# A change to a kernel

A Trainium2 kernel in Tile for eight cores. Each change is traced through the code before it is run; then its result is given, and at the end why.

## The inputs

From the reference program:

~~~python
D_MODEL = 1024
BATCH = 1
SEQ = 256
DEPTH = 2
N_MIXERS = 2
HEAD_DIM = 64
N_MIX_HEADS = 12
W_MIX = N_MIX_HEADS * HEAD_DIM
N_MEM_HEADS = 4
W_MEM = N_MEM_HEADS * HEAD_DIM
N_MEM = 256
GMLP_CHUNK = 128
MOBA_BLOCK = 256
MOBA_TOPK = 3
MOBA_Q_BLOCK = 64
D_FF = int(math.ceil(8 * D_MODEL / 3 / 256) * 256)
ALPHA = (2.0 * DEPTH) ** 0.25
BETA = (8.0 * DEPTH) ** -0.25
LN_EPS = 1e-5
kernel_name = "hybrid_gmlp_moba_memxattn_deepnorm"
_drawn_inputs = setup_float32
def setup_float32(seed: int = 0) -> dict:
    key = jax.random.key(0)
    ks = jax.random.split(key, 16)
    n_a = (DEPTH + 1) // 2
    n_b = DEPTH // 2
    D = D_MODEL
    nrm = jax.random.normal
    f32 = jnp.float32
    return {
        "x": nrm(ks[0], (BATCH, SEQ, D), f32),
        "mem": nrm(ks[1], (BATCH, N_MEM, D), f32),
        "a_w_in": nrm(ks[2], (n_a, D, 2 * W_MIX + W_MEM), f32) * D ** -0.5,
        "a_ln_v_g": 1.0 + 0.02 * nrm(ks[3], (n_a, W_MIX), f32),
        "a_ln_v_b": 0.02 * nrm(ks[4], (n_a, W_MIX), f32),
        "a_w_s": nrm(ks[5], (n_a, N_MIX_HEADS, GMLP_CHUNK, GMLP_CHUNK), f32) * GMLP_CHUNK ** -0.5,
        "a_b_s": 1.0 + 0.1 * nrm(ks[6], (n_a, N_MIX_HEADS, GMLP_CHUNK), f32),
        "b_w_in": nrm(ks[7], (n_b, D, 3 * W_MIX + W_MEM), f32) * D ** -0.5,
        "w_mem_kv": nrm(ks[8], (DEPTH, D, 2 * W_MEM), f32) * D ** -0.5,
        "w_mix_out": nrm(ks[9], (DEPTH, W_MIX + W_MEM, D), f32) * (W_MIX + W_MEM) ** -0.5 * BETA,
        "ln_mix_g": 1.0 + 0.02 * nrm(ks[10], (DEPTH, D), f32),
        "ln_mix_b": 0.02 * nrm(ks[11], (DEPTH, D), f32),
        "w_ffn_in": nrm(ks[12], (DEPTH, D, 2 * D_FF), f32) * D ** -0.5,
        "w_ffn_out": nrm(ks[13], (DEPTH, D_FF, D), f32) * D_FF ** -0.5 * BETA,
        "ln_ffn_g": 1.0 + 0.02 * nrm(ks[14], (DEPTH, D), f32),
        "ln_ffn_b": 0.02 * nrm(ks[15], (DEPTH, D), f32),
    }
def setup_float32(seed=0):
    import zlib
    import numpy as np
    out = dict(_drawn_inputs(seed))
    spreads = {}
    factors = {'a_ln_v_g': 99.127, 'a_ln_v_b': 97.308, 'a_b_s': 9.893, 'mem': 3.043, 'w_mem_kv': 2.908}
    for name, (base, spread) in spreads.items():
        noise = np.random.default_rng([zlib.crc32(name.encode()), seed]).standard_normal(out[name].shape)
        drawn = base * np.exp(spread * noise) if base else spread * noise
        out[name] = __import__('jax').numpy.asarray(drawn.astype(out[name].dtype))
    for name, factor in factors.items():
        out[name] = (out[name] * factor).astype(out[name].dtype)
    return out
def setup_inputs():
    return {k: jnp.asarray(v).astype(jnp.bfloat16) for k, v in setup_float32(0).items()}
~~~

## The kernel

This version passes the check below. Parts that the changes do not touch are left out, as marked.

~~~python
import concourse.bass as bass
from concourse import mybir
BF = mybir.dt.bfloat16
HF = mybir.dt.float16
F32 = mybir.dt.float32
I32 = mybir.dt.int32
AF = mybir.ActivationFunctionType
OP = mybir.AluOpType
AX = mybir.AxisListType
D = 1024
KT = 8
W_MIX = 768
D_FF = 2816
FF = 352
ALPHA = 4.0 ** 0.25
EPS = 1e-5
BIG = -1.0e30
FT = [(0, 128), (128, 128), (256, 96)]
def input_shard_spec():
    return {"w_ffn_out": (None, ("core_a", "core_b", "hbm"), None)}
ENG = mybir.EngineType
ORDER = """
tA tM0 tM1 vA cg:2 kq:2 m0:2 tB m0:2 vB u0:1 m0:1 kq:* sg0:2 mv m0:1 sg0:2 u0:1 m0:1 sg0:1 m0:1 sg0:1 u0:1 cg:1 sg0:1 m0:1
sg0:1 u0:1 sg0:* g0:1 m1:2 g0:2 m1:1 g0:1 m1:1 sg1:2 m1:1 u1:1 sg1:2 m1:1 u1:1 sg1:1 m1:1 sg1:1 u1:1 m1:1 sg1:1 m1:1 sg1:1 u1:1 sg1:* g1:*
lp:* ms:* c0:1
lA0:2 c0:* lA0:4 fA0:2 lB0:1 lA0:3 lB0:1 lA0:* fA0:2 lB0:1 fA0:2 lB0:3 fA0:1 lB0:2 fA0:1 fB0:2 lB0:2 fA0:1 lB0:* fA0:*
fB0:7 mk:* fB0:* lA1:6 cb:* aA:2 lB1:1 lA1:3 lB1:1 lA1:* aA:2 lB1:2 lB1:2 aA:1 lB1:1 aA:1 lB1:1 aA:1 lB1:1 aA:1 lB1:1 aA:1 lB1:1 aA:1 lB1:* aA:*
aB:4 aB:1 lA2:2 aB:1 lA2:1 aB:1 lA2:1 aB:1 lA2:2 aB:1 lA2:2 aB:1 lA2:2 aB:1 lA2:* fA1:2 aB:2 fA1:1 aB:1 fA1:1 aB:* fA1:2 c1:*
lB2:2 fA1:1 lB2:3 fA1:2 lB2:3 fA1:* fB1:2 lB2:* fB1:4 lA3:3 fB1:1 lA3:2 fB1:1 lA3:2 fB1:* lA3:* lB3:*
"""
def advance(g, n):
    for _ in range(n):
        if next(g, StopIteration) is StopIteration:
            return
def drain(g):
    for _ in g:
        pass
def kernel(tc, ins, outs):
    nc = tc.nc
    with tc.sbuf_pool(name="const", bufs=1) as cp, tc.sbuf_pool(name="wts", bufs=1) as wp, \
            tc.sbuf_pool(name="act", bufs=1) as ap, tc.sbuf_pool(name="tmp", bufs=2) as tp, \
            tc.psum_pool(name="psA", bufs=4) as pA, tc.psum_pool(name="psO", bufs=2) as pO, \
            tc.psum_pool(name="psY", bufs=2) as pY, \
            tc.manual_schedule(engines={ENG.PE, ENG.DVE, ENG.Activation, ENG.Pool, ENG.SP}):
        body(tc, nc, ins, outs[0], cp, wp, ap, tp, pA, pO, pY)
def body(tc, nc, ins, out, cp, wp, ap, tp, pA, pO, pY):
    groups = [list(range(8))]
    sp, act, V, g, mm = nc.sync, nc.scalar, nc.vector, nc.gpsimd, nc.tensor.matmul
    def wk(ap_):
        return ap_.rearrange("(k p) c -> p k c", p=128)
    def copy_act(o, i, scale=1.0):
        return act.activation(o, i, AF.Copy, scale=scale)
    def bankA(dt=F32, cols=512):
        return pA.tile([128, cols], dt, name="a")
    xT = ap.tile([128, KT, 256], BF, name="xT")
    memT = ap.tile([128, KT, 256], BF, name="memT")
    xP = ap.tile([128, 2, D], BF, name="xP")
    memP = ap.tile([128, 2, D], BF, name="memP")
    sp.dma_start(out=xP[:, 0, :], in_=ins["x"][0][0:128, :])
    for h in range(2):
        sp.dma_start(out=memP[:, h, :], in_=ins["mem"][0][h * 128:h * 128 + 128, :])
    pq = act.partition_id()
    hq = pq // 2
    idn = cp.tile([128, 128], BF, name="idn")
    idh = cp.tile([128, 128], HF, name="idh")
    onesf = cp.tile([128, 128], BF, name="ones")
    onesm = cp.tile([128, 128], BF, name="onesm")
    mskQ = cp.tile([128, 128], BF, name="mskQ")
    mskK = cp.tile([128, 128], BF, name="mskK")
    tril = cp.tile([128, 128], BF, name="tril")
    sel = cp.tile([128, 16], BF, name="sel")
    V.memset(onesf[:], 1.0)
    V.memset(onesm[:], 1.0 / D)
    V.memset(mskQ[:], 0.0)
    V.memset(mskK[:], 0.0)
    g.affine_select(out=idn[:], in_=onesf[:], compare_op=OP.is_equal, fill=0.0, base=0, pattern=[[-1, 128]], channel_multiplier=1)
    g.affine_select(out=tril[:], in_=onesf[:], compare_op=OP.is_ge, fill=0.0, base=0, pattern=[[1, 128]], channel_multiplier=-1)
    warm = cp.tile([128, 2], F32, name="warm")
    pid = sp.partition_id()
    pa = g.partition_id()
    pv = V.partition_id()
    hp = pid // 2
    ha = pa // 2
    a_in = wk(ins["a_w_in"][0])
    b_in = wk(ins["b_w_in"][0])
    Wv0 = wp.tile([128, KT, 96], BF, name="Wv0")
    Wu0 = wp.tile([128, KT, 96], BF, name="Wu0")
    Wq0 = wp.tile([128, KT, 64], BF, name="Wq0")
    Wkm = [wp.tile([128, KT, 64], BF, name=f"Wkm{l}") for l in range(2)]
    Wvm = [wp.tile([128, KT, 32], BF, name=f"Wvm{l}") for l in range(2)]
    ws = wp.tile([128, 2, 128], BF, name="ws")
    bs = wp.tile([1, 2, 128], BF, name="bs")
    lvg = wp.tile([1, 96], BF, name="lvg")
    lvbB = wp.tile([128, 96], BF, name="lvbB")
    prow = wp.tile([64, 128], BF, name="prow")
    Wmo = [wp.tile([128, D], BF, name=f"Wmo{l}") for l in range(2)]
    Wg = [wp.tile([128, KT, FF], BF, name=f"Wfg{l}") for l in range(2)]
    Wu = [wp.tile([128, KT, FF], BF, name=f"Wfu{l}") for l in range(2)]
    Wo = [wp.tile([128, 3, D], BF, name=f"Wo{l}") for l in range(2)]
    Wq1 = wp.tile([128, KT, 128], BF, name="Wq1")
    Wqm1 = wp.tile([128, KT, 64], BF, name="Wqm1")
    Wk1 = wp.tile([128, KT, 128], BF, name="Wk1")
    Wv1 = wp.tile([128, KT, 96], BF, name="Wv1")
    wkv = [wk(ins["w_mem_kv"][l]) for l in range(2)]
# ... lines 105 to 108 left out
    sp.dma_start(out=xP[:, 1, :], in_=ins["x"][0][128:256, :])
    sp.dma_start(out=Wu0[:, :, 0:64], in_=a_in[:, :, bass.ds(pid * 64, 64)])
    sp.dma_start(out=Wu0[:, :, 64:96], in_=a_in[:, :, bass.ds(pid * 32 + 512, 32)])
    sp.dma_start(out=Wvm[0][:], in_=wkv[0][:, :, bass.ds(pid * 32 + 256, 32)])
    sp.dma_start(out=lvg[:, 0:64], in_=ins["a_ln_v_g"][:, bass.ds(pid * 64, 64)])
    sp.dma_start(out=lvg[:, 64:96], in_=ins["a_ln_v_g"][:, bass.ds(pid * 32 + 512, 32)])
    sp.dma_start(out=lvbB[:, 0:64], in_=ins["a_ln_v_b"][:, bass.ds(pid * 64, 64)].to_broadcast([128, 64]))
    sp.dma_start(out=lvbB[:, 64:96], in_=ins["a_ln_v_b"][:, bass.ds(pid * 32 + 512, 32)].to_broadcast([128, 32]))
    def load_mo(l):
        w = ins["w_mix_out"][l]
        return [sp.dma_start(out=Wmo[l][0:64, :], in_=w[bass.ds(pid * 64, 64), :]),
                sp.dma_start(out=Wmo[l][64:96, :], in_=w[bass.ds(pid * 32 + 512, 32), :]),
                sp.dma_start(out=Wmo[l][96:128, :], in_=w[bass.ds(pid * 32 + 768, 32), :])]
    def load_fi(l, k0):
        w = wk(ins["w_ffn_in"][l])
        return [sp.dma_start(out=Wg[l][:, k0:k0 + 4, :], in_=w[:, k0:k0 + 4, bass.ds(pid * FF, FF)]),
                sp.dma_start(out=Wu[l][:, k0:k0 + 4, :], in_=w[:, k0:k0 + 4, bass.ds(pid * FF + D_FF, FF)])]
    def load_fo(l):
        w2 = ins["w_ffn_out"][l]
        return [sp.dma_start(out=Wo[l][0:rn, i, :], in_=w2[r0:r0 + rn, :]) for i, (r0, rn) in enumerate(FT)]
    load_mo(0)
    load_fi(0, 0)
    for i, nm in enumerate(["ln_mix_g", "ln_mix_b", "ln_ffn_g", "ln_ffn_b"]):
        sp.dma_start(out=prow[16 * i:16 * i + 16, :], in_=ins[nm].rearrange("l (k p) -> (l k) p", p=128))
    load_fi(0, 4)
    load_fo(0)
    later = [
        lambda: [sp.dma_start(out=Wkm[1][:], in_=wkv[1][:, :, bass.ds(hp * 64, 64)]),
                 sp.dma_start(out=Wvm[1][:], in_=wkv[1][:, :, bass.ds(pid * 32 + 256, 32)])],
        lambda: [sp.dma_start(out=Wqm1[:], in_=b_in[:, :, bass.ds(hp * 64 + 2304, 64)]),
                 sp.dma_start(out=Wq1[:, :, 0:64], in_=b_in[:, :, bass.ds(pid * 64, 64)])],
        lambda: [sp.dma_start(out=Wq1[:, :, 64:128], in_=b_in[:, :, bass.ds(hp * 64 + 512, 64)]),
                 sp.dma_start(out=Wk1[:, :, 0:64], in_=b_in[:, :, bass.ds(pid * 64 + 768, 64)])],
        lambda: [sp.dma_start(out=Wk1[:, :, 64:128], in_=b_in[:, :, bass.ds(hp * 64 + 1280, 64)]),
                 sp.dma_start(out=Wv1[:, :, 0:64], in_=b_in[:, :, bass.ds(pid * 64 + 1536, 64)]),
                 sp.dma_start(out=Wv1[:, :, 64:96], in_=b_in[:, :, bass.ds(pid * 32 + 2048, 32)])],
        lambda: load_mo(1),
        lambda: load_fi(1, 0),
        lambda: load_fi(1, 4),
        lambda: load_fo(1),
    ]
    def release(after):
        if later:
            for d in later.pop(0)():
                tc.add_manual_dep(d.ins, after.ins.name, mybir.DependencyInfo(mybir.DependencyClass.Sync, mybir.DependencyReason.DATA), reason="weights behind the exchange")
    g.dma_start(out=ws[:, 0, :], in_=ins["a_w_s"][0][bass.ds(pa, 1)].rearrange("g t s -> (g t) s"))
    g.dma_start(out=ws[:, 1, :], in_=ins["a_w_s"][0][bass.ds(ha + 8, 1)].rearrange("g t s -> (g t) s"))
    g.dma_start(out=bs[:, 0, :], in_=ins["a_b_s"][0][bass.ds(pa, 1), :])
    g.dma_start(out=bs[:, 1, :], in_=ins["a_b_s"][0][bass.ds(ha + 8, 1), :])
    Vx = ap.tile([128, 2, 4, 33], BF, name="Vx")
    Vmx = ap.tile([128, 2, 2, 33], BF, name="Vmx")
    V.memset(Vx[:], 1.0)
    V.memset(Vmx[:], 1.0)
    act.activation(warm[:, 0:1], onesf[:, 0:1], AF.Gelu_apprx_tanh)
    cpart = cp.tile([128, 2], F32, name="cpart")
    V.tensor_copy(idh[:], idn[:])
    with nc.allow_low_precision("0/1 selector"):
        V.tensor_reduce(out=sel[:], in_=idn[:].rearrange("p (r q) -> p q r", r=8), axis=AX.X, op=OP.add)
    V.tensor_copy(cpart[:, 0:1], idn[:, 0:1])
    V.tensor_scalar(out=cpart[:, 1:2], in0=idn[:, 1:2], scalar1=0.140625, scalar2=None, op0=OP.mult)
    prm = cp.tile([128, 4, 2, 8], F32, name="prm")
    galpha = cp.tile([128, 4, 2, 8], F32, name="galpha")
    gbt = cp.tile([128, 2, 2, 8, 2], HF, name="gbt")
    gsc = cp.tile([128, 4, 2, 8], F32, name="gsc")
    st_own = [ap.tile([128, 2], F32, name=f"st_own{h}") for h in range(2)]
    st_all = [ap.tile([128, 8, 2], F32, name=f"st_all{h}") for h in range(2)]
    NST = 4
    pb = [[ap.tile([128, D], BF, name=f"pb{s}{h}") for h in range(2)] for s in range(NST)]
    rc = [[ap.tile([128, D], BF, name=f"rc{s}{h}") for h in range(2)] for s in range(NST)]
    xs = [[ap.tile([128, 8, 16], HF, name=f"xs{s}{h}") for h in range(2)] for s in range(NST)]
    xg = [[ap.tile([128, 8, 8, 16], HF, name=f"xg{s}{h}") for h in range(2)] for s in range(NST - 1)]
    fin = [ap.tile([128, D], BF, name=f"fin{h}") for h in range(2)]
    xa = [[ap.tile([128, 8, 16], HF, name=f"xa{s}{h}") for h in range(2)] for s in range(NST)]
    sto = [[ap.tile([128, 24], F32, name=f"sto{s}{h}") for h in range(2)] for s in range(NST - 1)]
    sta = [[ap.tile([128, 8, 24], F32, name=f"sta{s}{h}") for h in range(2)] for s in range(NST - 1)]
    for r in sto:
        for t in r:
            V.memset(t[:], 0.0)
    shared = [st_all[0][:], st_all[1][:], fin[0][:], fin[1][:]] + [t[:] for l in (rc, xg, sta) for r in l for t in r]
    with tc.collective(replica_groups=groups, shared_outs=shared, sems=2 + 5 * NST - 2 + NST - 1 + 1) as cc:
        sems = list(cc.sems)
        def gather(dst, src, pat, rearr=False):
            s = sems.pop(0)
            kw = dict(rearrange=pat) if rearr else dict(repeat=pat)
            inc = cc.remote_dma_broadcast_einops(dst, src, remote_sem=s, **kw)
            cc.wait_inc(s, inc, acquire=[dst])
        def rsqrt_gen(v, shape, tag, res, dst=None):
            y0 = tp.tile(shape, I32, name="y0" + tag)
            V.tensor_scalar(out=y0[:], in0=v.bitcast(I32), scalar1=-0.5, scalar2=float(0x5F3759DF), op0=OP.mult, op1=OP.add)
            yield
            yf = y0[:].bitcast(F32)
            t = tp.tile(shape, F32, name="t" + tag)
            V.tensor_tensor(out=t[:], in0=v, in1=yf, op=OP.mult)
            yield
            w = tp.tile(shape, F32, name="w" + tag)
            V.tensor_tensor(out=w[:], in0=t[:], in1=yf, op=OP.mult)
            yield
            q = tp.tile(shape, F32, name="q" + tag)
            V.scalar_tensor_tensor(out=q[:], in0=w[:], scalar=-10.0 / 3.0, in1=w[:], op0=OP.add, op1=OP.mult)
            yield
            if dst is None:
                dst = tp.tile(shape, F32, name="r" + tag)[:]
            V.scalar_tensor_tensor(out=dst, in0=q[:], scalar=5.0, in1=yf, op0=OP.add, op1=OP.mult)
            res.append(dst)
            yield
        def reduce_out(s, h, o, scale):
            dst = pb[s][h]
            copy_act(dst[:, 0:512], o[0][:], scale)
            e = V.tensor_scalar(out=dst[:, 512:1024], in0=o[1][:], scalar1=scale, scalar2=None, op0=OP.mult)
            gather(rc[s][h][:], dst[:], "R (S p) f -> S (R p) f", rearr=True)
            release(e)
        def mix_out(l, h, mixT):
            o = [pO.tile([128, 512], F32, name="o") for _ in range(2)]
            for n in range(2):
                mm(o[n][:], mixT[:], Wmo[l][:, n * 512:n * 512 + 512], start=True, stop=True)
            return o
        def ln_gen(s, h, typ, l):
            last = s + 1 == NST
            gi = gsc[:, typ, l, :].unsqueeze(2).to_broadcast([128, 8, 16])
            bank = pY.tile([128, 512], F32, name="y")
            y = bank[:, 0:128].rearrange("p (k t) -> p k t", k=8)
            st = bank[:, 128:160].rearrange("p (a t) -> p a t", a=2)
            mm(y, idn[:], xa[s][h][:], start=True, stop=False)
            for k in range(KT):
                mm(y[:, k, :], rc[s][h][:, k * 128:k * 128 + 128], sel[:], start=False, stop=(k == KT - 1))
# ... lines 234 to 238 left out
            yb = tp.tile([128, 2, 8, 16], BF, name="yb")
# ... lines 240 to 246 left out
            me = tp.tile([128, 2, 16], F32, name="me")
            V.tensor_copy(me[:], st)
            yield
            msq = tp.tile([128, 16], F32, name="msq")
            V.tensor_tensor(out=msq[:], in0=me[:, 0, :], in1=me[:, 0, :], op=OP.mult)
            d = tp.tile([128, 8, 16], F32, name="d")
            V.tensor_tensor(out=d[:], in0=y, in1=me[:, 0:1, :].to_broadcast([128, 8, 16]), op=OP.subtract)
            yield
            v = tp.tile([128, 16], F32, name="v")
            V.scalar_tensor_tensor(out=v[:], in0=me[:, 1, :], scalar=EPS, in1=msq[:], op0=OP.add, op1=OP.subtract)
            gm = gsc if last else galpha
            dg = tp.tile([128, 8, 16], F32, name="dgl")
# ... lines 259 to 261 left out
            r = tp.tile([128, 16], F32, name="rr")[:] if last else sto[s][h][:, 0:16]
            yield from rsqrt_gen(v[:], [128, 16], "l", res, r)
            rb = r.unsqueeze(1).to_broadcast([128, 8, 16])
            z = tp.tile([128, 8, 16], F32, name="z")
            if last:
                V.tensor_tensor(out=z[:], in0=dg[:], in1=rb, op=OP.mult)
                yield
                V.tensor_tensor(out=xs[s][h][:], in0=z[:], in1=prm[:, typ + 1, l, :].unsqueeze(2).to_broadcast([128, 8, 16]), op=OP.add)
                yield
                pt = bankA(HF, D)
                for k in range(KT):
                    nc.tensor.transpose(pt[0:16, k * 128:k * 128 + 128], xs[s][h][:, k, :], idh[:])
                ot = ap.tile([16, D], BF, name=f"ot{h}")
                copy_act(ot[:, 0:512], pt[0:16, 0:512])
                V.tensor_copy(ot[:, 512:1024], pt[0:16, 512:1024])
                gather(fin[h][:], ot[:], "R t f -> S (R t) f")
                sp.dma_start(out=out[0, h * 128:h * 128 + 128, :], in_=fin[h][:])
            else:
                s1 = tp.tile([2, 16], F32, name="s1")
                V.scalar_tensor_tensor(out=s1[:], in0=v[0:2, :], scalar=cpart[0:2, 1:2], in1=r[0:2, :], op0=OP.mult, op1=OP.mult)
                V.tensor_tensor(out=z[:], in0=dg[:], in1=rb, op=OP.mult)
                V.scalar_tensor_tensor(out=sto[s][h][0:2, 16:24].bitcast(HF), in0=me[0:2, 0, :], scalar=cpart[0:2, 0:1], in1=s1[:], op0=OP.mult, op1=OP.add)
                gather(sta[s][h][:], sto[s][h][:], "R p f -> S p R f")
                V.scalar_tensor_tensor(out=xa[s + 1][h][:], in0=prm[:, typ + 1, l, :].unsqueeze(2).to_broadcast([128, 8, 16]), scalar=ALPHA, in1=z[:], op0=OP.mult, op1=OP.add)
            yield
        def r_of(s, h):
            return sta[s][h][:, :, 0:16]
        def ms_of(s, h):
            return sta[s][h][0:2, :, 16:24].bitcast(HF)
        def r_col(s, h, c, tag):
            jk = tp.tile([128, 8, 16], F32, name="jr")
            o = tp.tile([128, 1], F32, name="rc" + tag)
            V.scalar_tensor_tensor(out=jk[:], in0=idn[:].rearrange("p (r t) -> p r t", r=8), scalar=c, in1=r_of(s, h), op0=OP.mult, op1=OP.mult, accum_out=o[:])
            return o
        def neg_max_diag(sap, tag):
            m = tp.tile([128, 1], F32, name="m" + tag)
            V.tensor_reduce(out=m[:], in_=sap, axis=AX.X, op=OP.max, negate=True)
            yield
            dg = tp.tile([128, 128], BF, name="dg" + tag)
            V.tensor_scalar(out=dg[:], in0=idn[:], scalar1=m[:], scalar2=None, op0=OP.mult)
            return dg
        gv = [ap.tile([128, 96], F32, name=f"gv{h}") for h in range(2)]
        def tr_gen(dst, src, h):
            pt = bankA(BF, D)
            for k in range(KT):
                nc.tensor.transpose(pt[:, k * 128:k * 128 + 128], src[:, h, k * 128:k * 128 + 128], idn[:])
            V.tensor_copy(dst[:, :, h * 128:h * 128 + 128], pt[:].rearrange("p (k t) -> p k t", k=8))
            if dst is xT:
                V.tensor_scalar(out=xa[0][h][:], in0=xT[:, :, bass.ds(pv * 16 + h * 128, 16)], scalar1=ALPHA, scalar2=None, op0=OP.mult)
            yield
        def v_gen(h):
            ps = bankA()
            for k in range(KT):
                mm(ps[:, 0:96], xT[:, k, h * 128:h * 128 + 128], Wv0[:, k, :], start=(k == 0), stop=(k == KT - 1))
            act.activation(gv[h][:], ps[:, 0:96], AF.Gelu_apprx_tanh, accum_out=st_own[h][:, 0:1])
            jk = tp.tile([128, 96], F32, name="jk")
            act.activation(jk[:], gv[h][:], AF.Square, accum_out=st_own[h][:, 1:2])
            gather(st_all[h][:], st_own[h][:], "R p f -> S p R f")
            if h == 1:
                act.activation(warm[:, 1:2], onesf[:, 0:1], AF.Exp)
            yield
        def mask_gen():
            g.affine_select(out=mskQ[:], in_=mskQ[:], compare_op=OP.is_ge, fill=BIG, base=0, pattern=[[-1, 128]], channel_multiplier=1)
            g.affine_select(out=mskK[:], in_=mskK[:], compare_op=OP.is_ge, fill=BIG, base=0, pattern=[[1, 128]], channel_multiplier=-1)
            yield
        KmT = [ap.tile([64, 256], HF, name="KmT0"), ap.tile([128, 256], HF, name="KmT1")]
        def mem_k(l):
            ps = bankA()
            p0 = 64 * l
            for k in range(KT):
                mm(ps[p0:p0 + 64, 0:256], Wkm[l][:, k, :], memT[:, k, :], start=(k == 0), stop=(k == KT - 1))
            V.tensor_copy(KmT[l][p0:p0 + 64, :], ps[p0:p0 + 64, 0:256])
        def mem_v(l):
            ps = bankA()
            for j in range(2):
                for k in range(KT):
                    mm(ps[:, j * 32:j * 32 + 32], memT[:, k, j * 128:j * 128 + 128], Wvm[l][:, k, :], start=(k == 0), stop=(k == KT - 1))
            V.tensor_copy(Vmx[:, l, :, 0:32], ps[:, 0:64].rearrange("p (a b) -> p a b", a=2))
        qT0 = [ap.tile([64, 128], HF, name=f"qT0{h}") for h in range(2)]
        def kq_gen():
            mem_k(0)
            yield
            ps = bankA()
            for h in range(2):
                for k in range(KT):
                    mm(ps[0:64, h * 128:h * 128 + 128], Wq0[:, k, :], xT[:, k, h * 128:h * 128 + 128], start=(k == 0), stop=(k == KT - 1))
                V.tensor_copy(qT0[h][:], ps[0:64, h * 128:h * 128 + 128])
                yield
        mixT = [[ap.tile([128, 128], BF, name=f"mixT{l}{h}") for h in range(2)] for l in range(2)]
        def mem_gen(h):
# ... lines 352 to 361 left out
            PT = tp.tile([128, 2, 128], BF, name="PTm")
# ... lines 363 to 368 left out
            rcp = tp.tile([128, 1], F32, name="rcpm")
            V.reciprocal(rcp[:], po[:, 32:33])
            yield
            mq = tp.tile([128, 32], BF, name="mqm")
# ... lines 373 to 377 left out
        wT = cp.tile([128, 2, 128], BF, name="wT")
        Cg = cp.tile([96, 128], F32, name="Cg")
        gcol = cp.tile([96, 1], F32, name="gcol")
        def const_gen():
            for i in range(2):
# ... lines 383 to 385 left out
                yield
            psc = bankA()
            for (r0, rn, i) in ((0, 64, 0), (64, 32, 1)):
                mm(psc[r0:r0 + rn, 0:128], lvbB[:, r0:r0 + rn], wT[:, i, :], start=True, stop=False)
                mm(psc[r0:r0 + rn, 0:128], onesf[0:1, 0:rn], bs[:, i, :], start=False, stop=True)
            mm(psc[0:96, 128:129], lvg[:, :], onesf[0:1, 0:1], start=True, stop=True)
            V.tensor_scalar(out=Cg[:], in0=psc[0:96, 0:128], scalar1=0.5, scalar2=None, op0=OP.mult)
            V.tensor_scalar(out=gcol[:], in0=psc[0:96, 128:129], scalar1=0.5, scalar2=None, op0=OP.mult)
            yield
        uT = [ap.tile([96, 128], BF, name=f"uT{h}") for h in range(2)]
        def u_gen(h):
            ps = bankA()
            u = ps[0:96, 0:128]
            for k in range(KT):
                mm(u, Wu0[:, k, :], xT[:, k, h * 128:h * 128 + 128], start=(k == 0), stop=(k == KT - 1))
            uq = tp.tile([96, 128], F32, name="uq")
            act.activation(uq[:], u, AF.Square)
            yield
            ui = tp.tile([96, 128], F32, name="ui")
            V.scalar_tensor_tensor(out=ui[:], in0=uq[:], scalar=1.0 / 0.044715, in1=u, op0=OP.add, op1=OP.mult)
            yield
            ut = tp.tile([96, 128], F32, name="ut")
            act.activation(ut[:], ui[:], AF.Tanh, scale=0.044715 * 0.7978845608028654)
            yield
            V.scalar_tensor_tensor(out=uT[h][:], in0=ut[:], scalar=1.0, in1=u, op0=OP.add, op1=OP.mult)
            yield
        zz = [ap.tile([128, 96], BF, name=f"zv{h}") for h in range(2)]
        def stats_gen(h):
            mean = tp.tile([128, 2], F32, name="mean")
            V.tensor_reduce(out=mean[:], in_=st_all[h][:].rearrange("p r f -> p f r"), axis=AX.X, op=OP.add)
            yield
            mv = tp.tile([128, 1], F32, name="mv")
            V.tensor_scalar(out=mv[:], in0=mean[:, 0:1], scalar1=1.0 / W_MIX, scalar2=None, op0=OP.mult)
            e2 = tp.tile([128, 1], F32, name="e2")
            V.tensor_scalar(out=e2[:], in0=mean[:, 1:2], scalar1=1.0 / W_MIX, scalar2=EPS, op0=OP.mult, op1=OP.add)
            yield
            vv = tp.tile([128, 1], F32, name="vv")
            V.scalar_tensor_tensor(out=vv[:], in0=mv[:], scalar=mv[:], in1=e2[:], op0=OP.mult, op1=OP.subtract)
            yield
            vp = tp.tile([128, 1], F32, name="vp")
            V.tensor_scalar(out=vp[:], in0=vv[:], scalar1=-1.0, scalar2=None, op0=OP.mult)
            yield
            res = []
            yield from rsqrt_gen(vp[:], [128, 1], "v", res)
            rv = tp.tile([128, 1], F32, name="rv")
            V.tensor_scalar(out=rv[:], in0=res[0], scalar1=0.375, scalar2=None, op0=OP.mult)
            yield
            V.tensor_scalar(out=zz[h][:], in0=gv[h][:], scalar1=mv[:], scalar2=rv[:], op0=OP.subtract, op1=OP.mult)
            yield
        def gate_gen(h):
            sv = bankA()
            mm(sv[0:64, 0:128], zz[h][:, 0:64], wT[:, 0, :], start=True, stop=True)
            mm(sv[64:96, 0:128], zz[h][:, 64:96], wT[:, 1, :], start=True, stop=True)
            yield
            gt = tp.tile([96, 128], F32, name="gt")
            V.scalar_tensor_tensor(out=gt[:], in0=sv[0:96, 0:128], scalar=gcol[:], in1=Cg[:], op0=OP.mult, op1=OP.add)
            yield
            V.tensor_tensor(out=mixT[0][h][0:96, :], in0=gt[:], in1=uT[h][:], op=OP.mult)
            yield
            reduce_out(0, h, mix_out(0, h, mixT[0][h]), 1.0)
            yield
        def lp_gen():
            pt = bankA(BF, 1024)
            nc.tensor.transpose(pt[:, 0:64], prow[:], idn[0:64, 0:64])
            V.tensor_copy(prm[:].rearrange("p a b c -> p (a b c)"), pt[:, 0:64])
            V.tensor_scalar(out=gsc[:], in0=prm[:], scalar1=0.375, scalar2=None, op0=OP.mult)
            V.tensor_scalar(out=galpha[:], in0=prm[:], scalar1=0.375 * ALPHA, scalar2=None, op0=OP.mult)
            for i in range(2):
                V.tensor_scalar(out=gbt[:, i, :, :, 0], in0=prm[:, 2 * i], scalar1=-0.375, scalar2=None, op0=OP.mult)
                V.tensor_copy(gbt[:, i, :, :, 1], prm[:, 2 * i + 1])
            yield
        crow = [cp.tile([2, 2 * FF], HF, name=f"crow{l}") for l in range(2)]
        crb = cp.tile([2, 416], HF, name="crb")
        def crow_gen(l):
            for j, W in enumerate((Wg[l], Wu[l])):
                ps = bankA()
                for k in range(KT):
                    mm(ps[0:2, 0:FF], gbt[:, 0, l, k, :], W[:, k, :], start=(k == 0), stop=(k == KT - 1))
                V.tensor_copy(crow[l][:, j * FF:j * FF + FF], ps[0:2, 0:FF])
                yield
        def crb_gen():
            ps = bankA()
            for W, c0, n in ((Wqm1, 0, 64), (Wq1, 64, 128), (Wk1, 192, 128), (Wv1, 320, 96)):
                for k in range(KT):
                    mm(ps[0:2, c0:c0 + n], gbt[:, 1, 0, k, :], W[:, k, :], start=(k == 0), stop=(k == KT - 1))
            V.tensor_copy(crb[:], ps[0:2, 0:416])
            yield
        def ffn_gen(l, h):
            s = 2 * l
            src = xg[s][h]
            ms, r = ms_of(s, h), r_of(s, h)
            hT = tp.tile([128, 3, 128], BF, name="hT")
            G, U = bankA(), bankA()
            for ps, W in ((G, Wg[l]), (U, Wu[l])):
                for i, (c0, cn) in enumerate(FT):
                    for k in range(KT):
                        mm(ps[0:cn, i * 128:i * 128 + 128], W[:, k, c0:c0 + cn], src[:, :, k, :], start=(i == 0 and k == 0), stop=False)
                    yield
            for j, ps in enumerate((G, U)):
                for i in (2, 0, 1):
                    c0, cn = FT[i]
                    mm(ps[0:cn, i * 128:i * 128 + 128], crow[l][:, j * FF + c0:j * FF + c0 + cn], ms, start=False, stop=(i == 1))
            parts = ((128, 0, 2), (96, 2, 3))
            t1 = tp.tile([128, 384], F32, name="t1")
            th = tp.tile([128, 384], F32, name="th")
            gu = tp.tile([128, 384], F32, name="gu")
            def v4(t, pn, a, b):
                return t[0:pn, a * 128:b * 128].rearrange("p (i r t) -> p i r t", i=b - a, r=8)
            us = tp.tile([128, 384], F32, name="us")
            for pn, a, b in parts:
                copy_act(us[0:pn, a * 128:b * 128], U[0:pn, a * 128:b * 128])
            for pn, a, b in parts:
                V.tensor_tensor(out=v4(t1, pn, a, b), in0=v4(G, pn, a, b), in1=r[0:pn].unsqueeze(1).to_broadcast([pn, b - a, 8, 16]), op=OP.mult)
                act.activation(th[0:pn, a * 128:b * 128], t1[0:pn, a * 128:b * 128], AF.Tanh, scale=0.5)
            yield
            for pn, a, b in parts:
                sl = slice(a * 128, b * 128)
                V.tensor_tensor(out=gu[0:pn, sl], in0=G[0:pn, sl], in1=us[0:pn, sl], op=OP.mult)
            yield
            for pn, a, b in parts:
                sl = slice(a * 128, b * 128)
                V.scalar_tensor_tensor(out=hT[0:pn, a:b, :].rearrange("p a t -> p (a t)"), in0=th[0:pn, sl], scalar=1.0, in1=gu[0:pn, sl], op0=OP.add, op1=OP.mult)
            c = r_col(s, h, 0.5 ** 0.5, "f")
            c2 = tp.tile([128, 1], F32, name="c2")
            V.tensor_tensor(out=c2[:], in0=c[:], in1=c[:], op=OP.mult)
            yield
            o = [pO.tile([128, 512], F32, name="o") for _ in range(2)]
            for i, (c0, cn) in enumerate(FT):
                for n in range(2):
                    mm(o[n][:], hT[0:cn, i, :], Wo[l][0:cn, i, n * 512:n * 512 + 512], start=(i == 0), stop=(i == 2))
            yield
            reduce_out(2 * l + 1, h, o, c2[:])
            yield
        KsT = ap.tile([128, 256], HF, name="KsT")
        def attn_gen(h):
            src, ms, r = xg[1][h], ms_of(1, h), r_of(1, h)
            xc = tp.tile([128, KT, 128], HF, name="xc")
            V.tensor_copy(xc[:].rearrange("p k (r t) -> p k r t", r=8), src[:].rearrange("p r k t -> p k r t"))
# ... lines 524 to 532 left out
            msc = tp.tile([2, 128], HF, name="msc")
# ... lines 534 to 537 left out
            qmT = tp.tile([128, 128], HF, name="qmT")
            qT = tp.tile([128, 128], HF, name="qT")
# ... lines 540 to 550 left out
            for i, ps, c0 in ((2, bx, 0), (1, bx, 256), (0, by, 0)):
# ... lines 552 to 555 left out
                nm[i] = tp.tile([128, 1], F32, name=f"nm{i}")
                V.tensor_reduce(out=nm[i][:], in_=ps[:, c0:c0 + (nk if i < 2 else 256)], axis=AX.X, op=OP.max, negate=True)
                yield
            for i in (2, 1, 0):
                dgs[i] = tp.tile([128, 128], BF, name=f"dg{i}")
# ... lines 561 to 563 left out
            P = [None] * 3
            for i, ps, c0 in ((2, ex, 0), (1, ex, 256), (0, ey, 0)):
# ... lines 566 to 574 left out
                P[i] = tp.tile([128, 256], BF, name=f"PT{i}")
# ... lines 576 to 586 left out
            rcp = tp.tile([128, 4], F32, name="rcp")
            V.reciprocal(rcp[:], pg[:, :, 32])
            yield
            mq = tp.tile([128, 4, 32], BF, name="mq")
# ... lines 591 to 598 left out
        def memkv_gen():
            mem_k(1)
            yield
            mem_v(1)
            yield
        gens = {}
        def run(order):
            for step in order.split():
                name, _, n = step.partition(":")
                if n == "*":
                    drain(gens[name])
                else:
                    advance(gens[name], int(n or 1))
        def mv_gen():
            mem_v(0)
            yield
        gens.update(tA=tr_gen(xT, xP, 0), tB=tr_gen(xT, xP, 1), tM0=tr_gen(memT, memP, 0), tM1=tr_gen(memT, memP, 1),
                    vA=v_gen(0), vB=v_gen(1), mv=mv_gen(), cg=const_gen(), ms=mask_gen(),
                    m0=mem_gen(0), m1=mem_gen(1), u0=u_gen(0), u1=u_gen(1),
                    sg0=stats_gen(0), sg1=stats_gen(1), g0=gate_gen(0))
        gens.update(lp=lp_gen(), kq=kq_gen(), g1=gate_gen(1),
            lA0=ln_gen(0, 0, 0, 0), lB0=ln_gen(0, 1, 0, 0), fA0=ffn_gen(0, 0), fB0=ffn_gen(0, 1),
            lA1=ln_gen(1, 0, 2, 0), lB1=ln_gen(1, 1, 2, 0), aA=attn_gen(0), aB=attn_gen(1),
            lA2=ln_gen(2, 0, 0, 1), lB2=ln_gen(2, 1, 0, 1), fA1=ffn_gen(1, 0), fB1=ffn_gen(1, 1),
            lA3=ln_gen(3, 0, 2, 1), lB3=ln_gen(3, 1, 2, 1),
            c0=crow_gen(0), c1=crow_gen(1), cb=crb_gen(), mk=memkv_gen())
        run(ORDER)
~~~

## The check

Each version is built for the chip and then run in the instruction-level simulator with its race detector on. The run must end, and the outputs must be finite and agree with the reference within bounds. A version can fail by a data race, a semaphore race, a deadlock, NaN or inf, wrong values, a read of memory that it has not written, or a refusal by the build. The simulator fills memory that was never written with NaN and refuses most reads of bytes that still belong to an earlier tile. Tile gives a tile its slot at its first write; tiles of one tag take their slots in the order in which the code first writes them, while other ready work may be reordered; a deadlock over slots is found when the kernel is built.

## Change 1, to the kernel above

~~~diff
--- before.py
+++ after.py
@@ -20,10 +20,10 @@
     return {"w_ffn_out": (None, ("core_a", "core_b", "hbm"), None)}
 ENG = mybir.EngineType
 ORDER = """
-tA tM0 tM1 vA cg:2 kq:2 m0:2 tB m0:2 vB u0:1 m0:1 kq:* sg0:2 mv m0:1 sg0:2 u0:1 m0:1 sg0:1 m0:1 sg0:1 u0:1 cg:1 sg0:1 m0:1
-sg0:1 u0:1 sg0:* g0:1 m1:2 g0:2 m1:1 g0:1 m1:1 sg1:2 m1:1 u1:1 sg1:2 m1:1 u1:1 sg1:1 m1:1 sg1:1 u1:1 m1:1 sg1:1 m1:1 sg1:1 u1:1 sg1:* g1:*
-lp:* ms:* c0:1
-lA0:2 c0:* lA0:4 fA0:2 lB0:1 lA0:3 lB0:1 lA0:* fA0:2 lB0:1 fA0:2 lB0:3 fA0:1 lB0:2 fA0:1 fB0:2 lB0:2 fA0:1 lB0:* fA0:*
+tA tM0 tM1 vA kq tB kq m0:2 vB cg:2 m0:2 kq vB m0:1 u0:1 sg0:2 vB m1:1 sg0:1 mv u0:1 sg0:1 vB m0:1 sg0:1 u0:1 cg:1 sg0:1 m0:1 sg0:1
+u0:1 m0:1 sg0:1 m1:1 sg0:* m0:* g0:1 m1:1 g0:2 m1:1 g0:1 m1:1 u1:1 m1:1 sg1:2 u1:1 sg1:1 m1:1 sg1:1 u1:1 sg1:1 m1:1 sg1:1 u1:1 sg1:* m1:* g1:*
+lp ms
+lA0:6 lB0:1 lA0:3 lB0:1 lA0:* fA0:3 lB0:1 c0:1 fA0:3 c0:1 lB0:3 fA0:1 lB0:2 fA0:1 fB0:2 lB0:2 fA0:1 lB0:* fA0:*
 fB0:7 mk:* fB0:* lA1:6 cb:* aA:2 lB1:1 lA1:3 lB1:1 lA1:* aA:2 lB1:2 lB1:2 aA:1 lB1:1 aA:1 lB1:1 aA:1 lB1:1 aA:1 lB1:1 aA:1 lB1:1 aA:1 lB1:* aA:*
 aB:4 aB:1 lA2:2 aB:1 lA2:1 aB:1 lA2:1 aB:1 lA2:2 aB:1 lA2:2 aB:1 lA2:2 aB:1 lA2:* fA1:2 aB:2 fA1:1 aB:1 fA1:1 aB:* fA1:2 c1:*
 lB2:2 fA1:1 lB2:3 fA1:2 lB2:3 fA1:* fB1:2 lB2:* fB1:4 lA3:3 fB1:1 lA3:2 fB1:1 lA3:2 fB1:* lA3:* lB3:*
@@ -77,10 +77,8 @@
     g.affine_select(out=tril[:], in_=onesf[:], compare_op=OP.is_ge, fill=0.0, base=0, pattern=[[1, 128]], channel_multiplier=-1)
     warm = cp.tile([128, 2], F32, name="warm")
     pid = sp.partition_id()
-    pa = g.partition_id()
     pv = V.partition_id()
     hp = pid // 2
-    ha = pa // 2
     a_in = wk(ins["a_w_in"][0])
     b_in = wk(ins["b_w_in"][0])
     Wv0 = wp.tile([128, KT, 96], BF, name="Wv0")
@@ -130,31 +128,39 @@
     load_fi(0, 0)
     for i, nm in enumerate(["ln_mix_g", "ln_mix_b", "ln_ffn_g", "ln_ffn_b"]):
         sp.dma_start(out=prow[16 * i:16 * i + 16, :], in_=ins[nm].rearrange("l (k p) -> (l k) p", p=128))
-    load_fi(0, 4)
-    load_fo(0)
+    def ld(dst, src):
+        return [sp.dma_start(out=dst, in_=src)]
+    fi = [wk(ins["w_ffn_in"][l]) for l in range(2)]
+    def fg(l, k0):
+        return ld(Wg[l][:, k0:k0 + 4, :], fi[l][:, k0:k0 + 4, bass.ds(pid * FF, FF)])
+    def fu(l, k0):
+        return ld(Wu[l][:, k0:k0 + 4, :], fi[l][:, k0:k0 + 4, bass.ds(pid * FF + D_FF, FF)])
+    def fo(l, i):
+        r0, rn = FT[i]
+        return ld(Wo[l][0:rn, i, :], ins["w_ffn_out"][l][r0:r0 + rn, :])
+    def bw(dst, c0, n):
+        return ld(dst, b_in[:, :, bass.ds(c0, n)])
     later = [
-        lambda: [sp.dma_start(out=Wkm[1][:], in_=wkv[1][:, :, bass.ds(hp * 64, 64)]),
-                 sp.dma_start(out=Wvm[1][:], in_=wkv[1][:, :, bass.ds(pid * 32 + 256, 32)])],
-        lambda: [sp.dma_start(out=Wqm1[:], in_=b_in[:, :, bass.ds(hp * 64 + 2304, 64)]),
-                 sp.dma_start(out=Wq1[:, :, 0:64], in_=b_in[:, :, bass.ds(pid * 64, 64)])],
-        lambda: [sp.dma_start(out=Wq1[:, :, 64:128], in_=b_in[:, :, bass.ds(hp * 64 + 512, 64)]),
-                 sp.dma_start(out=Wk1[:, :, 0:64], in_=b_in[:, :, bass.ds(pid * 64 + 768, 64)])],
-        lambda: [sp.dma_start(out=Wk1[:, :, 64:128], in_=b_in[:, :, bass.ds(hp * 64 + 1280, 64)]),
-                 sp.dma_start(out=Wv1[:, :, 0:64], in_=b_in[:, :, bass.ds(pid * 64 + 1536, 64)]),
-                 sp.dma_start(out=Wv1[:, :, 64:96], in_=b_in[:, :, bass.ds(pid * 32 + 2048, 32)])],
+        lambda: fg(0, 4),
+        lambda: fu(0, 4),
+        lambda: fo(0, 0) + fo(0, 1),
+        lambda: fo(0, 2) + bw(Wq1[:, :, 0:64], pid * 64, 64),
+        lambda: bw(Wq1[:, :, 64:128], hp * 64 + 512, 64) + bw(Wqm1[:], hp * 64 + 2304, 64),
+        lambda: bw(Wk1[:, :, 0:64], pid * 64 + 768, 64) + bw(Wk1[:, :, 64:128], hp * 64 + 1280, 64),
+        lambda: bw(Wv1[:, :, 0:64], pid * 64 + 1536, 64) + bw(Wv1[:, :, 64:96], pid * 32 + 2048, 32),
+        lambda: ld(Wkm[1][:], wkv[1][:, :, bass.ds(hp * 64, 64)]) + ld(Wvm[1][:], wkv[1][:, :, bass.ds(pid * 32 + 256, 32)]),
         lambda: load_mo(1),
-        lambda: load_fi(1, 0),
-        lambda: load_fi(1, 4),
-        lambda: load_fo(1),
+        lambda: fg(1, 0) + fg(1, 4),
+        lambda: fu(1, 0),
+        lambda: fu(1, 4),
+        lambda: fo(1, 0),
+        lambda: fo(1, 1),
+        lambda: fo(1, 2),
     ]
     def release(after):
         if later:
             for d in later.pop(0)():
                 tc.add_manual_dep(d.ins, after.ins.name, mybir.DependencyInfo(mybir.DependencyClass.Sync, mybir.DependencyReason.DATA), reason="weights behind the exchange")
-    g.dma_start(out=ws[:, 0, :], in_=ins["a_w_s"][0][bass.ds(pa, 1)].rearrange("g t s -> (g t) s"))
-    g.dma_start(out=ws[:, 1, :], in_=ins["a_w_s"][0][bass.ds(ha + 8, 1)].rearrange("g t s -> (g t) s"))
-    g.dma_start(out=bs[:, 0, :], in_=ins["a_b_s"][0][bass.ds(pa, 1), :])
-    g.dma_start(out=bs[:, 1, :], in_=ins["a_b_s"][0][bass.ds(ha + 8, 1), :])
     Vx = ap.tile([128, 2, 4, 33], BF, name="Vx")
     Vmx = ap.tile([128, 2, 2, 33], BF, name="Vmx")
     V.memset(Vx[:], 1.0)
@@ -187,6 +193,12 @@
     shared = [st_all[0][:], st_all[1][:], fin[0][:], fin[1][:]] + [t[:] for l in (rc, xg, sta) for r in l for t in r]
     with tc.collective(replica_groups=groups, shared_outs=shared, sems=2 + 5 * NST - 2 + NST - 1 + 1) as cc:
         sems = list(cc.sems)
+        pa = g.partition_id()
+        ha = pa // 2
+        g.dma_start(out=ws[:, 0, :], in_=ins["a_w_s"][0][bass.ds(pa, 1)].rearrange("g t s -> (g t) s"))
+        g.dma_start(out=ws[:, 1, :], in_=ins["a_w_s"][0][bass.ds(ha + 8, 1)].rearrange("g t s -> (g t) s"))
+        g.dma_start(out=bs[:, 0, :], in_=ins["a_b_s"][0][bass.ds(pa, 1), :])
+        g.dma_start(out=bs[:, 1, :], in_=ins["a_b_s"][0][bass.ds(ha + 8, 1), :])
         def gather(dst, src, pat, rearr=False):
             s = sems.pop(0)
             kw = dict(rearrange=pat) if rearr else dict(repeat=pat)
@@ -213,8 +225,8 @@
             yield
         def reduce_out(s, h, o, scale):
             dst = pb[s][h]
-            copy_act(dst[:, 0:512], o[0][:], scale)
-            e = V.tensor_scalar(out=dst[:, 512:1024], in0=o[1][:], scalar1=scale, scalar2=None, op0=OP.mult)
+            V.tensor_scalar(out=dst[:, 0:512], in0=o[0][:], scalar1=scale, scalar2=None, op0=OP.mult)
+            e = copy_act(dst[:, 512:1024], o[1][:], scale)
             gather(rc[s][h][:], dst[:], "R (S p) f -> S (R p) f", rearr=True)
             release(e)
         def mix_out(l, h, mixT):
@@ -280,8 +292,9 @@
                 s1 = tp.tile([2, 16], F32, name="s1")
                 V.scalar_tensor_tensor(out=s1[:], in0=v[0:2, :], scalar=cpart[0:2, 1:2], in1=r[0:2, :], op0=OP.mult, op1=OP.mult)
                 V.tensor_tensor(out=z[:], in0=dg[:], in1=rb, op=OP.mult)
-                V.scalar_tensor_tensor(out=sto[s][h][0:2, 16:24].bitcast(HF), in0=me[0:2, 0, :], scalar=cpart[0:2, 0:1], in1=s1[:], op0=OP.mult, op1=OP.add)
+                e = V.scalar_tensor_tensor(out=sto[s][h][0:2, 16:24].bitcast(HF), in0=me[0:2, 0, :], scalar=cpart[0:2, 0:1], in1=s1[:], op0=OP.mult, op1=OP.add)
                 gather(sta[s][h][:], sto[s][h][:], "R p f -> S p R f")
+                release(e)
                 V.scalar_tensor_tensor(out=xa[s + 1][h][:], in0=prm[:, typ + 1, l, :].unsqueeze(2).to_broadcast([128, 8, 16]), scalar=ALPHA, in1=z[:], op0=OP.mult, op1=OP.add)
             yield
         def r_of(s, h):
@@ -301,25 +314,48 @@
             V.tensor_scalar(out=dg[:], in0=idn[:], scalar1=m[:], scalar2=None, op0=OP.mult)
             return dg
         gv = [ap.tile([128, 96], F32, name=f"gv{h}") for h in range(2)]
+        scr = bankA()
+        for _ in range(22):
+            mm(scr[:, 0:128], onesf[:], onesm[:], start=True, stop=True)
         def tr_gen(dst, src, h):
             pt = bankA(BF, D)
             for k in range(KT):
                 nc.tensor.transpose(pt[:, k * 128:k * 128 + 128], src[:, h, k * 128:k * 128 + 128], idn[:])
-            V.tensor_copy(dst[:, :, h * 128:h * 128 + 128], pt[:].rearrange("p (k t) -> p k t", k=8))
+            dv, pv_ = dst[:, :, h * 128:h * 128 + 128], pt[:].rearrange("p (k t) -> p k t", k=8)
+            if dst is xT and h == 1:
+                copy_act(dv, pv_)
+            else:
+                V.tensor_copy(dv, pv_)
             if dst is xT:
                 V.tensor_scalar(out=xa[0][h][:], in0=xT[:, :, bass.ds(pv * 16 + h * 128, 16)], scalar1=ALPHA, scalar2=None, op0=OP.mult)
             yield
         def v_gen(h):
             ps = bankA()
+            v = ps[:, 0:96]
             for k in range(KT):
-                mm(ps[:, 0:96], xT[:, k, h * 128:h * 128 + 128], Wv0[:, k, :], start=(k == 0), stop=(k == KT - 1))
-            act.activation(gv[h][:], ps[:, 0:96], AF.Gelu_apprx_tanh, accum_out=st_own[h][:, 0:1])
+                mm(v, xT[:, k, h * 128:h * 128 + 128], Wv0[:, k, :], start=(k == 0), stop=(k == KT - 1))
             jk = tp.tile([128, 96], F32, name="jk")
+            if h == 0:
+                act.activation(gv[h][:], v, AF.Gelu_apprx_tanh, accum_out=st_own[h][:, 0:1])
+            else:
+                yield from gelu2(gv[h][:], v, [128, 96], "v", st_own[h][:, 0:1])
             act.activation(jk[:], gv[h][:], AF.Square, accum_out=st_own[h][:, 1:2])
             gather(st_all[h][:], st_own[h][:], "R p f -> S p R f")
-            if h == 1:
+            if h == 0:
                 act.activation(warm[:, 1:2], onesf[:, 0:1], AF.Exp)
             yield
+        def gelu2(dst, u, shape, tag, acc=None):
+            uq = tp.tile(shape, F32, name="uq" + tag)
+            act.activation(uq[:], u, AF.Square)
+            yield
+            ui = tp.tile(shape, F32, name="ui" + tag)
+            V.scalar_tensor_tensor(out=ui[:], in0=uq[:], scalar=1.0 / 0.044715, in1=u, op0=OP.add, op1=OP.mult)
+            yield
+            ut = tp.tile(shape, F32, name="ut" + tag)
+            act.activation(ut[:], ui[:], AF.Tanh, scale=0.044715 * 0.7978845608028654)
+            yield
+            kw = {} if acc is None else dict(accum_out=acc)
+            V.scalar_tensor_tensor(out=dst, in0=ut[:], scalar=1.0, in1=u, op0=OP.add, op1=OP.mult, **kw)
         def mask_gen():
             g.affine_select(out=mskQ[:], in_=mskQ[:], compare_op=OP.is_ge, fill=BIG, base=0, pattern=[[-1, 128]], channel_multiplier=1)
             g.affine_select(out=mskK[:], in_=mskK[:], compare_op=OP.is_ge, fill=BIG, base=0, pattern=[[1, 128]], channel_multiplier=-1)
@@ -398,16 +434,7 @@
             u = ps[0:96, 0:128]
             for k in range(KT):
                 mm(u, Wu0[:, k, :], xT[:, k, h * 128:h * 128 + 128], start=(k == 0), stop=(k == KT - 1))
-            uq = tp.tile([96, 128], F32, name="uq")
-            act.activation(uq[:], u, AF.Square)
-            yield
-            ui = tp.tile([96, 128], F32, name="ui")
-            V.scalar_tensor_tensor(out=ui[:], in0=uq[:], scalar=1.0 / 0.044715, in1=u, op0=OP.add, op1=OP.mult)
-            yield
-            ut = tp.tile([96, 128], F32, name="ut")
-            act.activation(ut[:], ui[:], AF.Tanh, scale=0.044715 * 0.7978845608028654)
-            yield
-            V.scalar_tensor_tensor(out=uT[h][:], in0=ut[:], scalar=1.0, in1=u, op0=OP.add, op1=OP.mult)
+            yield from gelu2(uT[h][:], u, [96, 128], "u")
             yield
         zz = [ap.tile([128, 96], BF, name=f"zv{h}") for h in range(2)]
         def stats_gen(h):
@@ -416,17 +443,16 @@
             yield
             mv = tp.tile([128, 1], F32, name="mv")
             V.tensor_scalar(out=mv[:], in0=mean[:, 0:1], scalar1=1.0 / W_MIX, scalar2=None, op0=OP.mult)
+            nmv = tp.tile([128, 1], F32, name="nmv")
+            V.tensor_scalar(out=nmv[:], in0=mean[:, 0:1], scalar1=-1.0 / W_MIX, scalar2=None, op0=OP.mult)
             e2 = tp.tile([128, 1], F32, name="e2")
-            V.tensor_scalar(out=e2[:], in0=mean[:, 1:2], scalar1=1.0 / W_MIX, scalar2=EPS, op0=OP.mult, op1=OP.add)
+            V.tensor_scalar(out=e2[:], in0=mean[:, 1:2], scalar1=1.0 / W_MIX, scalar2=EPS * (1.0 if h == 0 else 4.0), op0=OP.mult, op1=OP.add)
             yield
             vv = tp.tile([128, 1], F32, name="vv")
-            V.scalar_tensor_tensor(out=vv[:], in0=mv[:], scalar=mv[:], in1=e2[:], op0=OP.mult, op1=OP.subtract)
-            yield
-            vp = tp.tile([128, 1], F32, name="vp")
-            V.tensor_scalar(out=vp[:], in0=vv[:], scalar1=-1.0, scalar2=None, op0=OP.mult)
+            V.scalar_tensor_tensor(out=vv[:], in0=nmv[:], scalar=mv[:], in1=e2[:], op0=OP.mult, op1=OP.add)
             yield
             res = []
-            yield from rsqrt_gen(vp[:], [128, 1], "v", res)
+            yield from rsqrt_gen(vv[:], [128, 1], "v", res)
             rv = tp.tile([128, 1], F32, name="rv")
             V.tensor_scalar(out=rv[:], in0=res[0], scalar1=0.375, scalar2=None, op0=OP.mult)
             yield
@@ -481,30 +507,39 @@
                     for k in range(KT):
                         mm(ps[0:cn, i * 128:i * 128 + 128], W[:, k, c0:c0 + cn], src[:, :, k, :], start=(i == 0 and k == 0), stop=False)
                     yield
-            for j, ps in enumerate((G, U)):
+            for j, ps in ((1, U), (0, G)):
                 for i in (2, 0, 1):
                     c0, cn = FT[i]
                     mm(ps[0:cn, i * 128:i * 128 + 128], crow[l][:, j * FF + c0:j * FF + c0 + cn], ms, start=False, stop=(i == 1))
-            parts = ((128, 0, 2), (96, 2, 3))
-            t1 = tp.tile([128, 384], F32, name="t1")
-            th = tp.tile([128, 384], F32, name="th")
-            gu = tp.tile([128, 384], F32, name="gu")
-            def v4(t, pn, a, b):
-                return t[0:pn, a * 128:b * 128].rearrange("p (i r t) -> p i r t", i=b - a, r=8)
-            us = tp.tile([128, 384], F32, name="us")
-            for pn, a, b in parts:
-                copy_act(us[0:pn, a * 128:b * 128], U[0:pn, a * 128:b * 128])
-            for pn, a, b in parts:
-                V.tensor_tensor(out=v4(t1, pn, a, b), in0=v4(G, pn, a, b), in1=r[0:pn].unsqueeze(1).to_broadcast([pn, b - a, 8, 16]), op=OP.mult)
-                act.activation(th[0:pn, a * 128:b * 128], t1[0:pn, a * 128:b * 128], AF.Tanh, scale=0.5)
-            yield
-            for pn, a, b in parts:
-                sl = slice(a * 128, b * 128)
-                V.tensor_tensor(out=gu[0:pn, sl], in0=G[0:pn, sl], in1=us[0:pn, sl], op=OP.mult)
-            yield
-            for pn, a, b in parts:
-                sl = slice(a * 128, b * 128)
-                V.scalar_tensor_tensor(out=hT[0:pn, a:b, :].rearrange("p a t -> p (a t)"), in0=th[0:pn, sl], scalar=1.0, in1=gu[0:pn, sl], op0=OP.add, op1=OP.mult)
+            t1 = tp.tile([128, 3, 128], F32, name="t1")
+            th = tp.tile([128, 3, 128], F32, name="th")
+            gu = tp.tile([128, 3, 128], F32, name="gu")
+            us = tp.tile([128, 3, 128], F32, name="us")
+            def ps_(t, i):
+                return t[0:FT[i][1], i * 128:i * 128 + 128]
+            for i in range(3):
+                copy_act(us[0:FT[i][1], i, :], ps_(U, i))
+            def f_t1(i):
+                n = FT[i][1]
+                V.tensor_tensor(out=t1[0:n, i, :].rearrange("p (r t) -> p r t", r=8), in0=ps_(G, i).rearrange("p (r t) -> p r t", r=8), in1=r[0:n], op=OP.mult)
+                act.activation(th[0:n, i, :], t1[0:n, i, :], AF.Tanh, scale=0.5)
+            def f_gu(i):
+                n = FT[i][1]
+                V.tensor_tensor(out=gu[0:n, i, :], in0=ps_(G, i), in1=us[0:n, i, :], op=OP.mult)
+            def f_h(i):
+                n = FT[i][1]
+                V.scalar_tensor_tensor(out=hT[0:n, i, :], in0=th[0:n, i, :], scalar=1.0, in1=gu[0:n, i, :], op0=OP.add, op1=OP.mult)
+            f_t1(0)
+            f_t1(1)
+            f_gu(0)
+            yield
+            f_t1(2)
+            f_h(0)
+            f_gu(1)
+            f_h(1)
+            yield
+            f_gu(2)
+            f_h(2)
             c = r_col(s, h, 0.5 ** 0.5, "f")
             c2 = tp.tile([128, 1], F32, name="c2")
             V.tensor_tensor(out=c2[:], in0=c[:], in1=c[:], op=OP.mult)
~~~

### Trace

1. The hunks in order.
   - ORDER: the first lines are reshuffled. `vB` now takes four single steps, `c0` moves into the `fA0` stretch, and `fB0:7 mk:* fB0:*` stays.
   - `pa`/`ha` and the four gpsimd loads of `ws`, `bs` move into the collective.
   - `load_fi(0, 4)` and `load_fo(0)` leave the direct stream, and `later` grows.
   - `reduce_out` swaps its engines and `e`.
   - `ln_gen` gains `release(e)`.
   - `scr` with 22 matmuls is added on a psA bank.
   - `tr_gen` copies xT half 1 on ScalarE.
   - `v_gen(1)` and `u_gen` use `gelu2` (tags uqv, uiv, utv, uqu, uiu, utu).
   - `stats_gen` gains `nmv`, loses `vp`, and scales EPS by 4 for h = 1.
   - `ffn_gen` splits into three slices.

2. Does `vB` finish before `sg1` reads `st_all[1]`? `gelu2` yields after uq, ui and ut. The fourth step writes `gv[1]`, squares it and gathers. ORDER names `vB` four times on its first two lines, before `sg1:2`. `gelu2` is defined below `v_gen`, but both are bound before `run(ORDER)`. The order holds.

3. Is the doubled `gv[1]` normalised correctly? `(ut+1)*u` is twice the GELU. The sum doubles and the sum of squares is four times as large. EPS becomes 4·EPS, so `vv = nmv*mv + e2` is four times var+EPS and `rv` is half. `(gv-mv)*rv` is unchanged. For h = 0 the factor is 1.0. Each instruction in `gelu2` has at most one PSUM tensor input (`u`), which the Trainium skill's PSUM page permits for VectorE.

4. Step counts for the other producers. `kq` has three steps: KmT[0], qT0[0], qT0[1]. The third `kq` comes before the first `m1:1`. `mv` follows five `m0` steps, as before, and one `m1` step. The middle of `mem_gen` is left out. `u0` takes four steps and ends before `g0:2`, whose second step multiplies by uT[0].

5. psA has four banks. Does any printed point hold five? `scr` is last accessed by its own matmuls. At `mv` the printed live tiles are vB's (its fourth step has not run) and u0's, plus whatever `mem_gen` holds, plus `mv` itself. With one scores bank for m1 that is four. The `mem_gen` lines are left out, so this count is not settled further. In `ffn_gen` G and U are two, a `c0` step adds one, and the overlap `fB0:2` adds fB0's G. Those fit.

6. `scr` operands: `onesf` and `onesm` are memset by VectorE at the top. Output is 128 fp32 columns, inside one 2 KiB bank. Nothing reads it. Closed.

7. ScalarE copying xT half 1: the source is a bf16 PSUM read and the destination is SBUF, both legal. The VectorE read for `xa[0][1]` follows in the code and Tile orders it. `ws` and `bs` are written before `cg:2` runs.

8. `ffn_gen` slices: `f_h(0)` follows `f_t1(0)` and `f_gu(0)`. `f_h(1)` follows `f_t1(1)` and `f_gu(1)`, and slice 2 is likewise. `us` is written for all three slices first. Slice 2 uses 96 rows everywhere. Both `crow[0]` halves are emitted by two `c0:1` before fA0's seventh step. U's and G's groups each still begin with one start over 128 rows. Values agree.

9. The `later` list, numbered:
   - 1 fg(0,4)
   - 2 fu(0,4)
   - 3 fo(0,0)+fo(0,1)
   - 4 fo(0,2)+Wq1 low
   - 5 Wq1 high+Wqm1
   - 6 Wk1
   - 7 Wv1
   - 8 Wkm[1]+Wvm[1]
   - 9 load_mo(1)
   - 10 fg(1,·)
   - 11 fu(1,0)
   - 12 fu(1,4)
   - 13 to 15 fo(1,0..2)

   Each DMA is emitted only when `later.pop(0)()` runs. Before the change Wkm[1]/Wvm[1] was entry 1, popped by g0; now it is entry 8. The question is whether eight releases come before each reader of entry 8.

10. The reader is `mk`: `mem_k(1)` reads `Wkm[l][:, k, :]`, then `mem_v(1)` reads `Wvm[1]`. Where is fB0 then? `ffn_gen` yields six times in the matmul loop, then after the first slice group (7), after f_h(1) (8), after c2 (9), after the output matmuls (10) and after `reduce_out` (11). fB0 has taken 2 + 7 = 9 steps when `mk:*` runs, so its release in step 11 comes after `mk`.

11. Printed releases before `mk`: g0 `reduce_out` (1), g1 (2), the new one in lA0 (3), in lB0 (4), and fA0's `reduce_out` (5). `lA1` starts after `fB0:*`. Printed lines give five, and entry 8 needs eight.

12. Do left-out lines add releases? The old code resolves this in part: `fA1:2` reads Wg[1] entries 6 and 7 with only five printed releases before it (g0, g1, fA0, fB0, aA), so unseen releases exist. Part of `ln_gen` is left out, including wherever `xs` is gathered into `xg`. One release with each such exchange would bring the count before `mk` to 7: g0, g1, two in lA0, two in lB0, fA0. That is still one short. Three unseen releases before `mk` would be needed.

13. The same supposition tested on the other readers:
    - fA0 reads Wg[0] and Wu[0] after entries 1 and 2, popped by g0 and g1.
    - Wo[0] (entries 3, 4) is out by the end of lA0.
    - `cb` needs entries 4 to 7, out by fA0's end.
    - Wo[1] (13 to 15): after `mk` come fB0, lA1 (2), lB1 (2), aA, lA2 (2), which makes 15 before `fA1:2`.

    Every reader but `mk` is served under that count, which makes one release per exchange consistent, though the lines are unseen.

14. What follows at `mk`: the tile Wkm[1] has no write before it in the code, because its load is emitted by fB0's `reduce_out`. So the matmul reads a tile into which nothing has been written. Were it given bytes, they would be NaN-filled.

15. Remaining places. ScalarE scaling by `c2` in `reduce_out` uses the form the other half used earlier, and `activation` returns the instruction for `e`. SP waits point at earlier VectorE or ScalarE instructions, and no cycle shows. SBUF growth is about 2.3 KiB from the uqv/uiv/utv buffers, and the whole sum cannot be formed here.

16. Weighing: the one fault found is the read of Wkm[1] by `mk` before its load. It does not depend on the schedule, because it lies in the emission order. The doubt rests on unseen releases in `ln_gen`. The forecast is a read of unwritten memory, met first at `mem_k(1)`.

Verdict before the run: it reads memory that it has not written, or goes out of bounds (chance of passing: 20 in 100).

### Result

The version read memory that it had not written, or went out of bounds.

~~~text
concourse.bass_interp.WorkerFailure: Worker process crashed during simulation: 1 (exit code 1), 2 (exit code 1), 3 (exit code 1), 4 (exit code 1), 8 (exit code 1)
Worker 1 raised RuntimeError: Attempt to read data for sbuf tensor Wkm1_149 (id: 23) accessed memory that's uninitialized
(The other workers' errors are in this exception's `raised`, and on stderr.)
~~~

## Trying a fix

Steps 10 to 14 found it: `Wkm1_149` in the message is Wkm[1], read uninitialized in `mem_k(1)`. Wvm[1] shares the late entry 8. Both loads have to leave by the fifth printed release, fA0's; joining entry 5 does that and makes no other entry later.

~~~diff
--- before.py
+++ after.py
@@ -146,8 +146,8 @@
         lambda: fo(0, 0) + fo(0, 1),
         lambda: fo(0, 2) + bw(Wq1[:, :, 0:64], pid * 64, 64),
-        lambda: bw(Wq1[:, :, 64:128], hp * 64 + 512, 64) + bw(Wqm1[:], hp * 64 + 2304, 64),
+        lambda: bw(Wq1[:, :, 64:128], hp * 64 + 512, 64) + bw(Wqm1[:], hp * 64 + 2304, 64)
+        + ld(Wkm[1][:], wkv[1][:, :, bass.ds(hp * 64, 64)]) + ld(Wvm[1][:], wkv[1][:, :, bass.ds(pid * 32 + 256, 32)]),
         lambda: bw(Wk1[:, :, 0:64], pid * 64 + 768, 64) + bw(Wk1[:, :, 64:128], hp * 64 + 1280, 64),
         lambda: bw(Wv1[:, :, 0:64], pid * 64 + 1536, 64) + bw(Wv1[:, :, 64:96], pid * 32 + 2048, 32),
-        lambda: ld(Wkm[1][:], wkv[1][:, :, bass.ds(hp * 64, 64)]) + ld(Wvm[1][:], wkv[1][:, :, bass.ds(pid * 32 + 256, 32)]),
         lambda: load_mo(1),
         lambda: fg(1, 0) + fg(1, 4),
~~~

`fA0:*` drains before `mk:*`, so five printed releases suffice for both loads. Entries 1 to 7 keep their places and the former 9 to 15 move one earlier, so no other reader loses its load. No tile or space is added. The risk is a second fault behind the first: `cb` still likely depends on releases in left-out lines of `ln_gen`, and the doubled `gv[1]` and moved gpsimd loads have not yet run to the end. These weigh little. Chance of passing: 84 in 100.

The patched version passed the check.

The run confirms that both loads now precede `mk`; the patched version was not run on a chip. The patch cures the fault. It gives up part of the intended spacing: Wkm[1] and Wvm[1] go three releases earlier, and the former entries 9 to 15 one earlier. The forecast's "likely" about `cb` guesses at left-out lines of `ln_gen`. The pass shows that at least seven releases precede `cb`, which reads Wv1 (entry 7), while the printed lines give six (g0, g1, lA0, lB0, fA0, fB0); where the others stand is not printed.

## Why change 1 failed

The rule comes from the code: a load in `later` is emitted only when `release` runs `later.pop(0)()`, so its place in the list must be no higher than the number of releases before its first reader. In the kernel that passed, first place protected the Wkm[1]/Wvm[1] load: g0's `reduce_out` popped it.

A chip would be harmed too (not run): nothing in the program loads the weights before the matmul, so KmT[1] would come from whatever bytes lay there.

The trace in hindsight. The trace's forecast was right. Steps 9 to 11 decided it, and recounted they hold, as do the 15 of step 13 under its supposition and the 2304 bytes behind step 15's "about 2.3 KiB". One detail of step 12 is false: the end of `attn_gen` is left out, so aA's release is not printed, and only four printed releases (g0, g1, fA0, fB0) come before the old `fA1:2`; its conclusion that unseen releases exist stands. Its count of 7 is inferred from left-out lines. The failing run settles that fewer than eight releases come before `mk`, and the patched version's pass shows that at least five do. Step 5's bank count over the left-out `mem_gen` lines is settled for the simulator and build by that pass.

To carry over. When loads are emitted from a queue popped by later events, and the queue is reordered or lengthened, count the pops that precede each reader in emission order and compare with the entry's new position.
